# A change to a kernel

A Trainium2 kernel in raw Bass. Each change is traced through the code before it is run; then its result is given, and at the end why.

## The inputs

From the reference program:

~~~python
D_MODEL = 1024
BATCH = 1
SEQ = 128
DEPTH = 2
DEC_BATCH = 1
DEC_SEQ = 256
PAST_LEN = 128
GRID_W = 64
N_EVEN = (DEPTH + 1) // 2
N_ODD = DEPTH // 2
EPS = 1e-6
GLA_HEADS = 4
GLA_DK = D_MODEL // 16
GLA_DV = D_MODEL // 8
GLA_RANK = 16
GLA_CHUNK = 64
GLA_GATE_TAU = 16.0
GMLP_GROUPS = 4
GMLP_DIM = D_MODEL // 8
GMLP_CHUNK = 128
ATT_HEADS = 8
ATT_KV_HEADS = 2
HEAD_DIM = D_MODEL // ATT_HEADS
Q_BLOCK = 128
ROPE_THETA = 10000.0
MOE_GROUPS = 4
MOE_PER_GROUP = 8
N_EXPERTS = MOE_GROUPS * MOE_PER_GROUP
MOE_TOPK = 2
D_EXPERT = D_MODEL // 4
GLA_QK_W = GLA_HEADS * GLA_DK
GLA_V_W = GLA_HEADS * GLA_DV
GMLP_W = GMLP_GROUPS * GMLP_DIM
EVEN_SPLITS = (GLA_QK_W, 2 * GLA_QK_W, 2 * GLA_QK_W + GLA_V_W, 2 * GLA_QK_W + 2 * GLA_V_W,
               2 * GLA_QK_W + 2 * GLA_V_W + GLA_RANK, 2 * GLA_QK_W + 2 * GLA_V_W + 2 * GLA_RANK,
               2 * GLA_QK_W + 2 * GLA_V_W + 2 * GLA_RANK + GMLP_W)
EVEN_MIX = GLA_V_W + GMLP_W
ATT_Q_W = ATT_HEADS * HEAD_DIM
~~~

The reference program's inputs, by name, type and shape:

~~~text
x_prompt: float32 [1, 128, 1024]
x_sample: float32 [1, 256, 1024]
state_gla: float32 [1, 1, 2, 4, 64, 128]
cache_k: float32 [1, 1, 128, 2, 128]
cache_v: float32 [1, 1, 128, 2, 128]
c: float32 [1, 1024]
c_ctx: float32 [1024]
w_mod: float32 [2, 1024, 6144]
b_mod: float32 [2, 6144]
norm1_g: float32 [2, 1024]
norm2_g: float32 [2, 1024]
w_in_even: float32 [1, 1024, 2592]
w_gate_up: float32 [1, 2, 16, 256]
b_gate_up: float32 [1, 2, 256]
gla_norm_g: float32 [1, 128]
w_spatial: float32 [1, 4, 128, 128]
b_spatial: float32 [1, 4, 128]
w_out_even: float32 [1, 1024, 1024]
w_in_odd: float32 [1, 1024, 1536]
q_norm_g: float32 [1, 128]
k_norm_g: float32 [1, 128]
w_out_odd: float32 [1, 1024, 1024]
w_router_group: float32 [2, 1024, 4]
b_router_group: float32 [2, 4]
w_router_expert: float32 [2, 1024, 32]
b_router_expert: float32 [2, 32]
w_exp_gate: float32 [2, 32, 1024, 256]
w_exp_up: float32 [2, 32, 1024, 256]
w_exp_down: float32 [2, 32, 256, 1024]
final_norm_g: float32 [1024]
~~~

## The kernel

This version passes the check below. Parts that the changes do not touch are left out, as marked.

~~~python
from contextlib import ExitStack
import numpy as np
import concourse.bass as bass
from concourse import mybir
P = 128
D = 1024
KC = D // P
NB = 3
T = NB * P
EPS = 1e-6
COLS = 512
RING = 6
# ... lines 13 to 16 left out
GROUPS = 4
ATT_HEADS, KV_HEADS, HD = 8, 2, 128
N_EXP, PER_GROUP, MOE_GROUPS = 32, 8, 4
F_EXP = D // 4
PAIRS = N_EXP // 2
SLOTS = 32
HEAVY, LIGHT = 6, 10
PASSES = 2 * HEAVY + LIGHT
MAX_ROUNDS = T // (2 * SLOTS)
# ... lines 26 to 37 left out
def shape_constants():
# ... lines 39 to 58 left out
    return {
        "k_ident": np.eye(P, dtype=np.float32),
        "k_before": (i[:, None] < i[None, :]).astype(np.float32),
        "k_iota": np.broadcast_to(np.arange(PLACES, dtype=np.float32), (P, PLACES)).copy(),
        "k_masks": masks,
        "k_pick": pick,
        "k_rope": rope,
        "k_dest": np.concatenate([np.broadcast_to(1.0 + i[:, None, None] + (T * np.arange(2))[None, :, None] + (P * np.arange(NB))[None, None, :],
                                                  (P, 2, NB)).astype(np.float32).reshape(P, 2 * NB),
                                  np.where((i // SLOTS) % 3 == 0, 0.0, NOWHERE).astype(np.float32)[:, None]], axis=1),
    }
MOD_GROUPS = {
    "front": [(0, 1), (0, 0)],
    "even": [(0, 2)],
    "gate": [(0, 3)],
    "scale": [(0, 4)],
    "norm_1": [(0, 5)],
    "router": [(1, 0)],
    "places": [(1, 1)],
    "norm_2": [(1, 2), (1, 4)],
    "attention": [(1, 3)],
    "norm_3": [(1, 5)],
}
MODS = [m for group in MOD_GROUPS.values() for m in group]
FRONT = len(MOD_GROUPS["front"])
MOD_BANKS = {"even": (4, 4), "gate": (0, 1), "scale": (2, 3), "norm_1": (5, 3), "router": (2, 3), "places": (2, 3), "norm_2": (2, 3),
# ... lines 85 to 91 stand in the diff
    for name, chunks in MOD_GROUPS.items():
        if name == group:
            return range(start, start + len(chunks))
        start += len(chunks)
def group_of(i):
    return next(name for name in MOD_GROUPS if i in mods(name))
def weight_chunks():
    def of(group):
        return [("mod", 2 * i + half) for i in mods(group) for half in range(2)]
    first = of("front") + [("even_in", 0)]
    for step in EVEN_PLAN:
        if step == "part":
            first += of("even")
        elif step in ("v0", "g0", "vg0", "u0"):
            first.append(("even_in", {"v0": 1, "g0": 2, "vg0": 3, "u0": 4}[step]))
    first += of("gate") + of("scale") + [("even_out", n) for n in range(2)] + of("norm_1") + of("router") + of("places")
    second = of("norm_2") + [("odd_in", n) for n in range(3)] + of("attention") + [("odd_out", n) for n in range(2)] + of("norm_3")
# ... lines 109 to 127 left out
def build(nc, d, outs):
    ctx = ExitStack()
    sems = {}
    def S(name):
        if name not in sems:
            sems[name] = ctx.enter_context(nc.semaphore(name))
        return sems[name]
# ... lines 135 to 138 left out
    with ctx:
        ring = sb("ring", RING * 4096)
        x_t = sb("x", NB * D)
        h_t = sb("h", NB * D)
        ht_t = sb("ht", KC * T)
        gs_t = sb("shift_scale", 4 * D)
        gt_t = sb("gate_rows", 2 * D)
        ar = sb("arena", 11264)
        ident = sb("ident", P)
        before = sb("before", P)
# ... lines 149 to 154 left out
        cond_t = sb("cond_silu", KC * 34)
        small = sb("small", 272)
        psum = ctx.enter_context(nc.psum_tensor("psum", [P, 8, 512], F32))
        mod_rows = nc.dram_tensor("mod_rows", (2, 6, 2, D), F32, kind="Internal").ap()
        h_rows = [nc.dram_tensor(f"h_rows_{l}", (T, D), F32, kind="Internal").ap() for l in range(2)]
        X = x_t[:, :].rearrange("p (b n) -> p b n", b=NB)
        H = h_t[:, :].rearrange("p (b n) -> p b n", b=NB)
        HT = ht_t[:, :].rearrange("p (b k t) -> p b k t", b=NB, k=KC)
        GS = gs_t[:, :].rearrange("p (a s n) -> p a s n", a=2, s=2)
        GT = gt_t[:, :].rearrange("p (s n) -> p s n", s=2)
        RC = ring[:, :].rearrange("p (r k n) -> p r k n", r=RING, k=KC)
        RG = ring[:, :].rearrange("p (r e k n) -> p r e k n", r=RING, e=2, k=KC)
        RD = ring[:, :].rearrange("p (r e k n) -> p r e k n", r=RING, e=2, k=2)
        RS = ring[:, :].rearrange("p (r e n) -> p r e n", r=RING, e=2)
        def bank(b):
            return psum[:, b, :]
# ... lines 171 to 195 left out
        col_tmp, col_gain, col_shift = (vm(16, "p (k s) -> p k s", k=KC) for _ in range(3))
# ... lines 197 to 200 left out
        ATT = ve(12 * P, "p (i t) -> p i t", i=12)
        V = ve(NB * 512, "p (b n) -> p b n", b=NB)
        SG = ve(NB * 512, "p (b n) -> p b n", b=NB)
        VG = ve(NB * 512, "p (b n) -> p b n", b=NB)
        U = ve(GROUPS * T, "p (g t) -> p g t", g=GROUPS)
        u_flat = U.rearrange("p g t -> p (g t)")
        WST = ve(GROUPS * P, "p (g t) -> p g t", g=GROUPS)
        bias_raw = u_flat[0:64, 512:1024]
        cond = WST.rearrange("p g t -> p (g t)")[:, 0:KC * 2].rearrange("p (k s) -> p k s", s=2)
        WA = VG[:, 0:1, 0:256].rearrange("p o (k n) -> p (o k) n", k=KC)
# ... lines 211 to 228 left out
        BN = BB.rearrange("p c t -> p (c t)")[:, 0:12 * 8].rearrange("p (i n) -> p i n", i=12)
        UPD = [QK.rearrange("p c t -> p (c t)")[:, i * 512:(i + 1) * 512] for i in range(2)]
        vo = View(ar)
        QKV = vo(NB * 1536, "p (b n) -> p b n", b=NB)
        KT = vo(KV_HEADS * 4 * P, "p (g b t) -> p g b t", g=KV_HEADS, b=4)
        CK = vo(256)
        CV = vo(256)
        ROPE = vo(256, "p (b c n) -> p b c n", b=2, c=2)
        GQ, GK = vo(P), vo(P)
        PR0 = vo(1536)
        SQ_QK = vo(1536)
        ROPE_TMP = [SQ_QK[:, 0:512], SQ_QK[:, 512:1024], PR0[:, 0:512], PR0[:, 512:1024]]
        UPD_O = ROPE_TMP[0:2]
        QT = H[:, :, :].rearrange("p b n -> p (b n)").rearrange("p (h t) -> p h t", h=8)
        vg_ = View(gs_t)
        PR = [PR0.rearrange("p (h n) -> p h n", h=4), vg_(1536, "p (h n) -> p h n", h=4)]
# ... lines 245 to 251 stand in the diff
        WR = vx(KC * 36, "p (k n) -> p k n", k=KC)
        BR = vx(40)[0:1, 0:36]
        oh_sum = vx(4 * 32, "p (b n) -> p b n", b=4)
        def rounded_at(name, cols):
            tile = rounded(name, "arena", vx.at, cols)
            vx(cols)
            return tile
        Y_HI = rounded_at("y_top", 512)
        Y_LO = rounded_at("y_low", 512)
        in_slot = vx(6 * 2 * SLOTS, "p (i s) -> p i s", i=6)
        SGM = [vx(256, parts=2 * SLOTS) for _ in range(2)]
        HID = [vx(256, parts=2 * SLOTS) for _ in range(2)]
        to_token = [rounded_at(f"to_token_{v}", T) for v in range(2)]
        UPD_M = [vx(512) for _ in range(2)]
        key_add, key, rank, larger, light = vx(PAIRS), vx(PAIRS), vx(PAIRS), vx(PAIRS), vx(PAIRS)
        order = vx(PAIRS)
        LG = vx(NB * 36, "p (b n) -> p b n", b=NB)
        g_max, g_idx, g_sum, g_prob = vx(3), vx(3), vx(3), vx(3)
        g_tmp = vx(12, "p (b n) -> p b n", b=NB)
        e_mask = vx(NB * 32, "p (b n) -> p b n", b=NB)
        top_v = vx(NB * 8, "p (b n) -> p b n", b=NB)
        top_i = vx(NB * 8, "p (b n) -> p b n", b=NB)
        top_f = vx(NB * 2, "p (b n) -> p b n", b=NB)
        gates = vx(6, "p (j b) -> p j b", j=2)
        oh = [vx(NB * 32, "p (b n) -> p b n", b=NB) for _ in range(2)]
        rival = vx(NB * 2, "p (b n) -> p b n", b=NB)
        pos = vx(6, "p (j b) -> p j b", j=2)
        passed = vx(6 * 11, "p (i k) -> p i k", i=6)
        h32, i64 = vx(6), vx(6)
        ef, odd, slot_p, slot_c = vx(6), vx(6), vx(6), vx(6)
        rank_t, is_heavy, place_a, place_b = (vx(6) for _ in range(4))
        n_max, n_light, n_rounds, n_tmp, n_tmp2 = vx(1), vx(1), vx(1), vx(5), vx(5)
        rounds = vx(1)
        in_pair = vx(12 * PLACES, "p (i f c) -> p i f c", i=6, f=2)
# ... lines 286 to 288 left out
        in_first = vx(24, "p (i c) -> p i c", i=6)
        first_row, first_tmp = vx(4), vx(4)
        tab_tmp = vx(PLACES)
        tab = vx(3 * PLACES, "p (f c) -> p f c", f=3)
        from_row = [vx(1) for _ in range(2)]
        token = [vx(2) for _ in range(2)]
        ACC = ht_t[:, :].rearrange("p (b n) -> p b n", b=NB)
        iota32 = iota[:, 0:32]
        def col_src(j):
            name, n = CHUNKS[j]
            if name == "mod":
                l, part = MODS[n // 2]
                c = 2 * part + n % 2
                return d["w_mod"][l].rearrange("(p k) n -> p k n", k=KC)[:, :, c * COLS:(c + 1) * COLS]
            if name == "even_in":
                c = EVEN_COLS[n]
                return d["w_in_even"][0].rearrange("(k p) n -> p k n", k=KC)[:, :, c:c + COLS]
            if name == "even_out":
                return d["w_out_even"][0].rearrange("(k p) n -> p k n", k=KC)[:, :, n * COLS:(n + 1) * COLS]
            if name == "odd_in":
                return d["w_in_odd"][0].rearrange("(p k) n -> p k n", k=KC)[:, :, n * COLS:(n + 1) * COLS]
            return d["w_out_odd"][0].rearrange("(k p) n -> p k n", k=KC)[:, :, n * COLS:(n + 1) * COLS]
# ... lines 311 to 332 left out
        def _(sp):
# ... lines 334 to 338 left out
            with nc.allow_non_contiguous_dma(reason="small vectors by channel"):
                sp.dma_start(cond[:, :, 0:1].rearrange("p k s -> p (k s)"), d["c_ctx"].rearrange("(p k) -> p k", k=KC)).then_inc(S("cond_in"), 16)
                sp.dma_start(cond[:, :, 1:2].rearrange("p k s -> p (k s)"), d["c"][0].rearrange("(p k) -> p k", k=KC)).then_inc(S("cond_in"), 16)
            sp.dma_start(ident[:, :], d["k_ident"]).then_inc(S("front_small"), 16)
            sp.dma_start(pick[:, :], d["k_pick"]).then_inc(S("front_small"), 16)
            sp.dma_start(bias_rows[0:16, :], d["b_mod"][0, 0:2 * D].rearrange("(r c) -> r c", c=P)).then_inc(S("front_small"), 16)
            sp.dma_start(bias_rows[16:24, :], d["norm1_g"][0].rearrange("(r c) -> r c", c=P)).then_inc(S("front_small"), 16)
            for j in range(len(FIRST)):
                if j == 2 * FRONT + 1:
                    for r in (0, 32):
                        sp.dma_start(bias_raw[r:r + 24, :], d["b_mod"].rearrange("l (n c) -> (l n) c", c=COLS)).then_inc(S("mod_small"), 16)
                        for part in range(2):
                            gains = d[("norm1_g", "norm2_g")[part]].rearrange("l (h c) -> (l h) c", c=COLS)
                            sp.dma_start(bias_raw[r + 24 + 4 * part:r + 28 + 4 * part, :], gains).then_inc(S("mod_small"), 16)
# ... lines 353 to 355 left out
            def experts(l, before_first):
# ... lines 357 to 360 left out
                R = rounds_of(sp, l)
# ... lines 362 to 375 left out
            R = experts(0, lambda slot: used_up(sp, last_in(slot, len(FIRST))))
# ... lines 377 to 391 left out
        def _(pool):
            def load(dst, src, sem):
                pool.dma_start(dst, src).then_inc(S(sem), 16)
            def load_rows(u, part, dst, sem):
                n = dst.shape[1]
                l = u // 2
                src = mod_rows[l, 3 * (u % 2) + part[0]:3 * (u % 2) + part[1]].rearrange("a s n -> (a s n)")
                pool.dma_start(dst, src.rearrange("(o n) -> o n", o=1).broadcast_to([P, n])).then_inc(S(sem), 16)
            with nc.allow_non_contiguous_dma(reason="small vectors by channel"):
                load(WA, d["w_in_even"][0].rearrange("(k p) n -> p k n", k=KC)[:, :, A_COL:A_COL + 2 * GLA_RANK], "decay_small")
# ... lines 402 to 404 left out
            for j in range(4):
                for a in range(2):
                    rows = slice(32 * j + a * GLA_RANK, 32 * j + (a + 1) * GLA_RANK)
# ... lines 408 to 422 left out
            def load_router(l):
                with nc.allow_non_contiguous_dma(reason="router weights"):
                    load(WR[:, :, 0:4], d["w_router_group"][l].rearrange("(k p) n -> p k n", k=KC), "router_in")
                    load(WR[:, :, 4:36], d["w_router_expert"][l].rearrange("(k p) n -> p k n", k=KC), "router_in")
                    load(BR[:, 0:4], d["b_router_group"][l].rearrange("(o n) -> o n", o=1), "router_in")
                    load(BR[:, 4:36], d["b_router_expert"][l].rearrange("(o n) -> o n", o=1), "router_in")
            def store_mod(i, rows, sem):
                l, part = MODS[i]
                for half in range(2):
                    pool.dma_start(mod_rows[l, part, :, half * COLS:(half + 1) * COLS], rows[2 * half:2 * half + 2, :]).then_inc(S(sem), 16)
# ... lines 433 to 443 left out
            store_rest("even")
# ... lines 445 to 453 left out
            store_rest("gate")
            store_rest("scale")
# ... lines 456 to 461 left out
            def experts(l):
                u = 2 * l + 1
                def M(name):
                    return S(f"moe{l}_{name}")
# ... lines 466 to 470 left out
                for v in range(2):
                    pool.memset(XS[v], 0.0).then_inc(S("rows_cleared"), 1)
# ... lines 473 to 475 left out
                if l == 0:
                    store_rest("router")
# ... lines 478 to 481 left out
                def gather(q, v, static=False):
# ... lines 483 to 486 left out
                    pool.indirect_dma_start(XS[v], None, h_rows[l], bass.IndirectOffsetOnAxis(ap=from_row[v][:, 0:1].bitcast(U32), axis=0),
# ... lines 488 to 499 left out
                if l == 0:
                    store_rest("places")
# ... lines 502 to 507 left out
                R = rounds_of(pool, l)
# ... lines 509 to 515 left out
            store_rest("norm_2")
# ... lines 517 to 533 left out
            load(GS[:, 0, 0, :], d["final_norm_g"].rearrange("(o n) -> o n", o=1).broadcast_to([P, D]), "rows_in")
# ... lines 535 to 540 left out
        def _(pe):
# ... lines 542 to 545 left out
            def turn(b, first_bank, ready, count):
                pe.wait_ge(S(ready), count)
                for half in range(2):
                    for kk in range(4):
                        t = pe.transpose(psum[:, first_bank + half, kk * P:(kk + 1) * P], H[:, b, 4 * half + kk:D:KC], ident[:, :])
                    t.then_inc(S("turned"), 1)
            def turn_flat(b):
                pe.wait_ge(S("h_ready"), 2 * b + 2)
                for half in range(2):
                    for kk in range(4):
                        k = 4 * half + kk
                        t = pe.transpose(psum[:, 2 * b + half, kk * P:(kk + 1) * P], H[:, b, k * P:(k + 1) * P], ident[:, :])
                    t.then_inc(S("turned"), 1)
            def turn_for_router(u, b):
                if b > 0:
                    transposed(u, b - 1)
                for half in range(2):
                    pe.wait_ge(S("h_ready"), 2 * NB * u + 2 * b + half + 1)
                    for kk in range(4):
                        k = 4 * half + kk
                        t = pe.transpose(psum[:, ROUTER_TURN_BANK[u] + half, kk * P:(kk + 1) * P], H[:, b, k * P:(k + 1) * P], ident[:, :])
# ... lines 567 to 570 left out
            def project(to, b, w, cols=COLS):
                for k in range(KC):
                    mm = pe.matmul(psum[:, to, 0:cols], HT[:, b, k, :], w[:, k, :], start=(k == 0), stop=(k == KC - 1))
                return mm
            def project_out(first, last, w, sem):
                for c in range(first, last):
                    b, n = divmod(c, 2)
                    project(OUT_BANKS[2][c], b, w[n]).then_inc(S(sem), 1)
            def mod_products(i):
                if i < FRONT:
                    to = 6
                    if i >= 1:
                        pe.wait_ge(S("mod_part_sb"), i)
                else:
                    to, sum_bank = MOD_BANKS[group_of(i)]
                    pe.wait_ge(S("mod_part_sb"), i)
                    if (to == sum_bank or scaled(i - 1)) and i > FRONT:
                        pe.wait_ge(S("rest_row_ready"), i - FRONT)
                for half in range(2):
                    w = chunk("mod", 2 * i + half)
                    for r in range(2):
                        for j in range(4):
                            k = 4 * r + j
                            mm = pe.matmul(psum[32 * j:32 * j + 32, to, :], cond_silu[:, k, 2 - 2 * half:34 - 2 * half], w[:, k, :],
                                           start=(half == 0 and r == 0), stop=(half == 1 and r == 1))
                    mm.then_inc(S("mod_part_ps"), 1)
            def mod_sum(i):
                l, part = MODS[i]
                bias = 12 * l + 2 * part
                gain = 24 + 4 * (part // 3) + 2 * l
                pe.wait_ge(S("mod_part_sb"), i + 1)
                gain_bank, to = MOD_BANKS[group_of(i)]
# ... lines 603 to 609 left out
                pe.matmul(psum[0:4, to, :], pick[:, 0:4], parts, start=True, stop=False)
                pe.matmul(psum[0:4, to, :], pick_bias[:, 2 * bias:2 * bias + 4], mod_bias[:, :], start=False, stop=True).then_inc(S("mod_sum_ps"), 1)
            def mod_columns(i):
                pe.wait_ge(S("mod_part_sb"), i + 1)
                for kk in range(4):
                    to = psum[:, 7 - i, 0:16].rearrange("p (h k s) -> p k h s", h=2, k=4)[:, kk]
                    mm = pe.matmul(to, mod_part[i][:, kk * P:(kk + 1) * P], pick[:, 0:4], start=True, stop=True)
                mm.then_inc(S("mod_columns"), 1)
# ... lines 618 to 620 left out
            pe.transpose(psum[:, 7, 16:40], bias_rows, ident[0:24, 0:24])
# ... lines 622 to 628 left out
            for r in range(2):
                for j in range(4):
                    mm = pe.matmul(psum[32 * j:32 * j + 32, 6, 0:T], WA[:, 4 * r + j, :], HT[:, :, 4 * r + j, :], start=(r == 0), stop=(r == 1))
            mm.then_inc(S("decay_in_ps"), 1)
            def by_channel(to, w, c):
                for k in range(KC):
                    mm = pe.matmul(psum[:, to, 0:T], w[:, k, c * P:(c + 1) * P], HT[:, :, k, :], start=(k == 0), stop=(k == KC - 1))
                return mm
# ... lines 637 to 643 left out
            def scores(n):
# ... lines 645 to 651 left out
                for i in range(6):
                    for r in range(2):
                        rows = slice(64 * r, 64 * r + 64)
                        b, c = divmod(i, 2)
                        mm = pe.matmul(psum[:, 2 * r + i // 4, (i % 4) * P:(i % 4 + 1) * P], src[rows, 2 + c, b * P:(b + 1) * P],
                                       src[rows, c, b * P:(b + 1) * P], start=True, stop=True)
                mm.then_inc(S("scores_ps"), 1)
            def turn_to_end():
# ... lines 660 to 662 left out
                for a in range(2):
                    for jc in range(4):
                        t = pe.transpose(psum[:, (7, 4)[a], jc * P:(jc + 1) * P], E2[:, 2 + a, jc % 2, (jc // 2) * P:(jc // 2 + 1) * P], ident[:, :])
                    t.then_inc(S("sides_turned"), 1)
            def states():
                pe.wait_ge(S("kdt_ready"), 2)
                for a in range(2):
                    for j in range(2):
                        blk = j if a == 0 else 2 * j
                        for h in range(GLA_HEADS):
                            c, r = divmod(h, 2)
                            mm = pe.matmul(psum[64 * r:64 * r + 64, (7, 4)[a], (2 * j + c) * P:(2 * j + c + 1) * P],
                                           KDT[:, 4 * a + 2 * j + c, 64 * r:64 * r + 64], V[:, blk, h * P:(h + 1) * P], start=True, stop=True)
                mm.then_inc(S("state_ps"), 1)
# ... lines 677 to 679 left out
            even_mod = mods("even")[0]
            for step in EVEN_PLAN:
                if isinstance(step, int):
                    scores(step)
                elif step == "part":
# ... lines 685 to 688 left out
                elif step == "wst":
                    pe.wait_ge(S("q_ready"), 1)
                    pe.wait_ge(S("even_first"), 16 * 2)
                    for g in range(GROUPS):
                        t = pe.transpose(psum[:, 4, g * P:(g + 1) * P], WS_RAW[:, g, :], ident[:, :])
# ... lines 694 to 712 left out
            gate, scale = mods("gate")[0], mods("scale")[0]
            pe.wait_ge(S("att_merged"), 16)
            mod_products(gate)
            up(2, w)
            mod_sum(gate)
            mod_products(scale)
            up(3, w)
            mod_sum(scale)
            pe.wait_ge(S("states_ready"), 2)
            for b in range(NB):
                if b > 0:
                    pe.wait_ge(S("rest_row_ready"), b + 1)
                for h in range(GLA_HEADS):
                    c, r = divmod(h, 2)
                    to = psum[:, b, h * P:(h + 1) * P]
                    mm = pe.matmul(to, ATT[:, 6 * r + 2 * b + c, :], V[:, b, h * P:(h + 1) * P], start=True, stop=(b == 0))
                    if b > 0:
                        fwd = (S0 if b == 1 else S1)[:, 0, h, :]
                        bwd = (S1 if b == 1 else S0)[:, 1, h, :]
                        pe.matmul(to, E2[:, 0, c, (b - 1) * P:b * P], fwd, start=False, stop=False)
                        mm = pe.matmul(to, E2[:, 1, c, (b - 1) * P:b * P], bwd, start=False, stop=True)
                mm.then_inc(S("gla_out"), 1)
            pe.wait_ge(S("u_ready"), 4)
            pe.wait_ge(S("decay_small"), 16 * 11)
            for b in range(NB):
                to = bank((3, 7, 4)[b])
                pe.wait_ge(S("vg_normed"), b + 1)
                pe.matmul(to, ones[0:1, :], spatial_bias, start=True, stop=False)
                for g in range(GROUPS):
                    mm = pe.matmul(to[:, g * P:(g + 1) * P], VG[:, b, g * P:(g + 1) * P], WST[:, g, :], start=False, stop=(g == GROUPS - 1))
                mm.then_inc(S("spatial_ps"), 1)
            def out_part(c, first):
                b, n = divmod(c, 2)
                for k in range(4) if first else range(4, KC):
                    mm = pe.matmul(bank(OUT_BANKS[0][c]), HT[:, b, k, :], w[n][:, k, :], start=(k == 4), stop=(k == 3))
                if first:
                    mm.then_inc(S("even_out_ps"), 1)
            def turn_out(b):
                pe.wait_ge(S("o_ready"), b + 1)
                for k in range(4):
                    t = pe.transpose(psum[:, b, k * P:(k + 1) * P], H[:, b, k * P:(k + 1) * P], ident[:, :])
# ... lines 754 to 777 left out
            def experts(l):
                u = 2 * l + 1
                def M(name):
                    return S(f"moe{l}_{name}")
                pe.wait_ge(S("router_in"), 16 * 4 * (l + 1))
                def logits(b):
                    transposed(u, b)
                    to = psum[:, 7, b * 36:(b + 1) * 36]
                    for k in range(KC):
                        pe.matmul(to, HT[:, b, k, :], WR[:, k, :], start=(k == 0), stop=False)
                    return pe.matmul(to, ones[0:1, :], BR, start=False, stop=True)
# ... lines 789 to 796 left out
                if l == 0:
                    mod_products(mods("router")[0])
# ... lines 799 to 801 left out
                for a in range(NB):
                    mm = pe.matmul(psum[:, 6, (a + 1) * 32:4 * 32], ones[:, :], oh_sum[:, a:a + 1, :].broadcast_to([P, NB - a, 32]),
                                   start=False, stop=(a == NB - 1))
                mm.then_inc(S("routing_ps"), 1)
                if l == 0:
                    mod_sum(mods("router")[0])
                    mod_products(mods("places")[0])
                pe.wait_ge(S("routing_sb"), 3 * l + 2)
                for i in range(6):
                    for side in range(2):
                        rows = slice(2 * SLOTS * side, 2 * SLOTS * (side + 1))
                        mm = pe.matmul(psum[rows, 5, 0:4], in_slot[:, i, :], in_first[:, i, :], start=(i == 0), stop=(i == 5))
                mm.then_inc(S("routing_ps"), 1)
                if l == 0:
                    mod_sum(mods("places")[0])
                pe.wait_ge(S("routing_sb"), 3 * l + 3)
                for i in range(6):
                    for side in range(2):
# ... lines 820 to 838 stand in the diff
                                    mm.then_inc(M("back_ps"), 1)
                def results_of(q):
                    pe.wait_ge(M("y_top"), q + 3)
                    pe.wait_ge(M("y_low"), q + 3)
                    pe.wait_ge(M("to_token"), q + 2)
                    pe.wait_ge(M("added"), q * 6 + 12)
                def one_pass(r, p):
                    q = r * PASSES + p
                    v = p % 2
                    heavy = p < 2 * HEAVY
                    place = p // 2 if heavy else p - HEAVY
                    u = place % 2
                    new_weights = not heavy or p % 2 == 0
                    def weights_in(a):
                        slot = 3 * u + a
                        pe.wait_ge(S(f"{('first', 'second')[l]}_in_{slot}"), (r * PAIRS + (place - u)) * 8 + 16 + landed[slot])
                    if new_weights:
                        weights_in(0)
                        weights_in(1)
                    pe.wait_ge(M("x_sb"), q + 1)
                    pe.wait_ge(M("hidden"), q + 2)
                    if l == 0 and p == 0:
                        pe.wait_ge(S("rest_row_ready"), mods("places")[0] - FRONT + 1)
                    for k in range(KC):
# ... lines 863 to 869 stand in the diff
                    if p == 0:
                        pe.wait_ge(S("table_ready"), 2 * l + 2)
                        pe.wait_ge(S("rows_cleared"), 7 * l + 7)
                    results_of(q - 1)
                    combine(q - 1, 1 - v, range(0, 2))
                    pe.wait_ge(M("hidden"), q + 3)
                    pe.sem_inc(S("pe_waited"), 1)
                    for k in range(2):
                        t = pe.transpose(psum[:, 2, 256 + 2 * SLOTS * k:256 + 2 * SLOTS * (k + 1)], HID[v][:, k:256:2], ident[0:2 * SLOTS, 0:2 * SLOTS])
                    t.then_inc(M("hidden_ps"), 1)
                    combine(q - 1, 1 - v, range(2, 3))
                    pe.wait_ge(M("hidden_t"), q + 1)
                    if new_weights:
                        weights_in(2)
                    for k in range(2):
                        for n in range(2):
                            for e in range(2):
                                to = 2 * SLOTS * n + SLOTS * e
                                mm = pe.matmul(psum[to:to + SLOTS, 4, :], HTS[v][:, k, SLOTS * e:SLOTS * (e + 1)],
                                               RD[:, 3 * u + 2, e, k, n * 512:(n + 1) * 512], start=(k == 0), stop=(k == 1))
                    mm.then_inc(M("down"), 1)
                part_ = (FIRST, SECOND)[l]
                start_ = l * len(FIRST)
                landed = [16 * sum(slot_of(start_ + j) == slot for j in range(len(part_))) for slot in range(RING)]
                pe.sem_inc(M("back_ps"), 6)
                pe.sem_inc(M("hidden_ps"), 2)
                pe.sem_inc(M("down"), 2)
                pe.wait_ge(S("rest_row_ready"), mods(f"norm_{u}")[0] - FRONT + 1)
                turn_rows(0, 0)
                R = rounds_of(pe, l)
                with pe.Fori(0, R) as r:
                    for p in range(PASSES):
                        one_pass(r, p)
                last = R * PASSES - 1
                results_of(last)
                combine(last, 1, range(0, NB))
                return last
            last = experts(0)
            gate, gain = mods("norm_2")
            mod_products(gate)
            pe.wait_ge(S("moe0_added"), last * 6 + 14)
            mod_sum(gate)
            mod_products(gain)
            w = chunk("odd_in", 0)
            for b in range(NB):
                if b > 0:
                    transposed(2, b - 1)
                turn(b, 0, "h_ready", 2 * NB * 2 + 2 * b + 2)
                transposed(2, b)
                project(4 + b, b, w).then_inc(S("odd_in_ps"), 1)
                if b == 0:
                    mod_sum(gain)
            w = chunk("odd_in", 1)
            pe.wait_ge(S("rest_row_ready"), gain - FRONT + 1)
            for b in range(NB):
                project((7, 2, 3)[b], b, w).then_inc(S("odd_in_ps"), 1)
            w = chunk("odd_in", 2)
            for i in range(6):
                part, b = divmod(i, 3)
                if i < 4:
                    pe.wait_ge(S("qkv_ready"), i + 1)
                cols = slice(256 * part, 256 * part + 256)
# ... lines 932 to 939 left out
            for g in range(KV_HEADS):
                t = pe.transpose(psum[:, 7, g * P:(g + 1) * P], CK[:, g * P:(g + 1) * P], ident[:, :])
            t.then_inc(S("sides_turned"), 1)
            def turn_heads(to, b, cols, heads):
                for h in range(heads):
                    t = pe.transpose(to[:, h * P:(h + 1) * P], QKV[:, b, cols + h * P:cols + (h + 1) * P], ident[:, :])
                return t
            for half in range(2):
# ... lines 948 to 950 left out
                for b in range(NB):
                    turn_heads(bank(3 * half + b), b, 512 * half, 4).then_inc(S("heads_turned"), 1)
            pe.wait_ge(S("heads_t_ready"), 1)
            pe.wait_ge(S("qk_normed"), 3)
            for b in range(NB):
                t = turn_heads(psum[:, 6 + b // 2, (b % 2) * 256:(b % 2) * 256 + 256], b, D, KV_HEADS)
                if b >= 1:
                    t.then_inc(S("heads_turned"), 1)
            def att_scores(i):
# ... lines 960 to 964 left out
                for hh in range(4):
                    mm = pe.matmul(psum[:, hh, 0:keys.shape[1] * P], QT[:, 4 * g + hh, b * P:(b + 1) * P], keys, start=True, stop=True)
                    if hh % 2 == 1:
                        mm.then_inc(S("att_scores_ps"), 1)
            def turn_probs(i):
# ... lines 970 to 972 left out
                for kb in range(1 if i < 2 else 3):
                    for hh in range(4):
                        t = pe.transpose(psum[:, 4 + kb, hh * P:(hh + 1) * P], PR[i % 2][:, hh, kb * P:(kb + 1) * P], ident[:, :])
                t.then_inc(S("probs_turned"), 1)
            def att_values(i):
# ... lines 978 to 982 left out
                for kb in range(blocks):
# ... lines 984 to 987 left out
                    mm = pe.matmul(bank(7), vals, PT[:, kb, :], start=(kb == 0), stop=(kb == blocks - 1))
                mm.then_inc(S("probs_t_used"), 1)
# ... lines 990 to 1003 left out
        def att_out(act, i):
            b, g = divmod(i, 2)
            act.wait_ge(S("probs_t_used"), i + 1)
            act.copy(OT[:, b, 4 * g:4 * g + 4, :], bank(7).rearrange("p (h t) -> p h t", h=4)).then_inc(S("att_out_ready"), 1)
        @block.scalar
        def _(act):
            def norm_block(u, b):
                for n in range(2):
# ... lines 1012 to 1015 left out
                    cols = slice(n * 512, (n + 1) * 512)
                    a = act.activation(H[:, b, cols], X[:, b, cols], ACT.Square, scale=D ** -0.5, accum_out=ss[:, 2 * b + n:2 * b + n + 1])
# ... lines 1018 to 1023 left out
            def mod_part_copy(i):
                act.wait_ge(S("mod_part_ps"), 2 * i + 2)
                act.copy(rest_buffers(i)[0], bank(MOD_BANKS[group_of(i)][0])).then_inc(S("mod_part_sb"), 1)
            def mod_row_copy(i):
                part_bank, sum_bank = MOD_BANKS[group_of(i)]
                _, rows, gains = rest_buffers(i)
                act.wait_ge(S("mod_sum_ps"), i - FRONT + 1)
                if scaled(i):
                    act.copy(gains, psum[0:4, part_bank, :])
                    act.activation(rows, psum[0:4, sum_bank, :], ACT.Identity, bias=1.0).then_inc(S("rest_row_ready"), 1)
                else:
                    act.copy(rows, psum[0:4, sum_bank, :]).then_inc(S("rest_row_ready"), 1)
# ... lines 1036 to 1039 left out
            def ht_block(u, b, both=True):
                first_bank = 0 if u == 2 else ROUTER_TURN_BANK[u]
                for half in range(2 if both else 1):
                    act.wait_ge(S("turned"), 6 * TURNS.index(u) + 2 * b + half + 1)
                    act.copy(HT[:, b, 4 * half:4 * half + 4, :],
                             bank(first_bank + half).rearrange("p (k t) -> p k t", k=4)).then_inc(S(("ht_top", "ht_low")[half]), 1)
# ... lines 1046 to 1052 left out
            for i in range(FRONT):
                act.wait_ge(S("mod_part_ps"), 2 * i + 2)
                act.copy(mod_part[i], bank(6)).then_inc(S("mod_part_sb"), 1)
            act.wait_ge(S("columns_ready"), 1)
            for b in range(NB):
                s = min(b, 1)
                act.wait_ge(S("turned"), 2 * b + 1)
                for k in range(4):
                    a = act.activation(HT[:, b, k, :], psum[:, 2 * b, k * P:(k + 1) * P], ACT.Identity, bias=col_shift[:, k, s:s + 1], scale=col_gain[:, k, s:s + 1])
                a.then_inc(S("ht_top"), 1)
            act.wait_ge(S("decay_in_ps"), 1)
            act.copy(AT, psum[:, 6, 0:T]).then_inc(S("decay_in_ready"), 1)
            def evacuate(name, dst, b):
                act.wait_ge(S(f"{name}_ps"), b + 1)
                act.copy(dst[:, b, :], bank(5 + b)).then_inc(S(f"{name}_ready"), 1)
# ... lines 1068 to 1072 left out
            act.activation(EZ, EZ, ACT.Exp, scale=-1.0).then_inc(S("z_logs"), 1)
# ... lines 1074 to 1076 left out
            def level_exp(n):
                act.wait_ge(S("decays_ready"), n)
                act.activation(EX[(n - 1) % 2], EX[(n - 1) % 2], ACT.Exp, scale=1.0 / GLA_TAU).then_inc(S("decays_exp"), 1)
            def to_end_exps():
                act.wait_ge(S("sums_ready"), 1)
                act.activation(E2[:, 0], BF[:, :, P:T], ACT.Exp, scale=1.0 / GLA_TAU)
                act.activation(E2[:, 1], BB[:, :, P:T], ACT.Exp, scale=1.0 / GLA_TAU)
                act.activation(E2[:, 2:4], E2[:, 2:4], ACT.Exp, scale=1.0 / GLA_TAU)
                act.activation(dec_f.rearrange("p (c o) -> p c o", o=1), BF[:, :, 2 * P - 1:2 * P], ACT.Exp, scale=1.0 / GLA_TAU)
                act.activation(dec_b.rearrange("p (c o) -> p c o", o=1), BB[:, :, 2 * P:2 * P + 1], ACT.Exp, scale=1.0 / GLA_TAU).then_inc(S("to_end_exp"), 1)
# ... lines 1087 to 1089 left out
            even_mod = mods("even")[0]
            for step in EVEN_PLAN:
# ... lines 1092 to 1099 left out
                elif step == "part":
# ... lines 1101 to 1103 left out
                elif step == "kdt":
                    inverse_root("ln", ln_v, ln_rs)
                    for a in range(2):
                        act.wait_ge(S("sides_turned"), a + 2)
                        act.copy(KDT[:, 4 * a:4 * a + 4, :].rearrange("p i t -> p (i t)"), bank((7, 4)[a])).then_inc(S("kdt_ready"), 1)
# ... lines 1109 to 1119 left out
            gate, scale = mods("gate")[0], mods("scale")[0]
            mod_part_copy(gate)
            up(2)
            mod_row_copy(gate)
            mod_part_copy(scale)
            up(3)
            mod_row_copy(scale)
# ... lines 1127 to 1133 left out
            for b in range(NB):
                act.wait_ge(S("o_turned"), b + 1)
                act.copy(HT[:, b, 0:4, :], bank(b).rearrange("p (k t) -> p k t", k=4)).then_inc(S("o_ht"), 1)
            def experts(l):
                u = 2 * l + 1
                def M(name):
                    return S(f"moe{l}_{name}")
                def store_rows(b):
                    act.wait_ge(S("h_ready"), 2 * NB * u + 2 * b + 2)
                    act.dma_start(h_rows[l][b * P:(b + 1) * P, :], H[:, b, :]).then_inc(S("h_stored"), 16)
                norm_block(u, 0)
                norm_block(u, 1)
                ht_block(u, 0)
                store_rows(0)
                norm_block(u, 2)
                ht_block(u, 1)
                store_rows(1)
                mod_part_copy(mods(f"norm_{u}")[0])
                ht_block(u, 2, both=False)
                store_rows(2)
                mod_row_copy(mods(f"norm_{u}")[0])
                act.wait_ge(S("router_sub"), l + 1)
                act.activation(g_tmp, g_tmp, ACT.Exp)
                act.activation(rival[:, :, 0:1], rival[:, :, 1:2], ACT.Exp).then_inc(S("router_exp"), 1)
                if l == 0:
                    mod_copies(mods("router"))
# ... lines 1160 to 1166 stand in the diff
                    last_of_pair = p >= 2 * HEAVY or p % 2 == 1
                    act.wait_ge(M("gate_up"), q + 1)
                    if last_of_pair:
                        act.sem_inc(M("gate_up_used"), 1)
                    act.wait_ge(M("hidden"), q + 1)
                    act.activation(SGM[v], psum[2 * SLOTS:4 * SLOTS, 2, 0:256], ACT.Silu).then_inc(M("gated"), 1)
                    x_copy(q + 1)
                    act.wait_ge(M("token_looked_up"), q * 2 + 2)
                    act.wait_ge(M("back_ps"), q * 6 + 12)
                    act.wait_ge(M("down"), q + 3)
                    if last_of_pair:
                        act.sem_inc(M("down_used"), 1)
                    act.activation(Y_HI, bank(4), ACT.Copy, scale=token[v][:, 1:2]).then_inc(M("y_top"), 1)
                act.sem_inc(M("y_top"), 2)
                x_copy(0)
                R = rounds_of(act, l)
# ... lines 1183 to 1186 left out
            gate, gain = mods("norm_2")
            mod_part_copy(gate)
            norm_block(2, 0)
            mod_row_copy(gate)
# ... lines 1191 to 1197 left out
            for i in range(12):
                act.wait_ge(S("odd_in_ps"), i + 1)
                if i < 6:
                    n, b = divmod(i, 3)
                    act.copy(QKV[:, b, n * 512:(n + 1) * 512], bank((4, 5, 6, 7, 2, 3)[i])).then_inc(S("qkv_ready"), 1)
# ... lines 1203 to 1205 left out
                part, b = divmod(i - 6, 3)
                act.copy(QKV[:, b, D + 256 * part:D + 256 * part + 256], psum[:, (4 + i - 6) % 8, 0:256]).then_inc(S("qkv_ready"), 1)
# ... lines 1208 to 1213 left out
            act.copy(KT[:, :, 1, :], psum[:, 7, 0:256].rearrange("p (g t) -> p g t", g=2)).then_inc(S("heads_t_ready"), 1)
            for i in range(6):
                half, b = divmod(i, 3)
                act.wait_ge(S("heads_turned"), i + 1)
                act.copy(QT[:, 4 * half:4 * half + 4, b * P:(b + 1) * P],
                         bank(i).rearrange("p (h t) -> p h t", h=4)).then_inc(S("heads_t_ready"), 1)
            act.wait_ge(S("heads_turned"), 7)
            act.copy(KT[:, :, 0:3:2, :], bank(6).rearrange("p (b g t) -> p g b t", b=2, g=2)).then_inc(S("heads_t_ready"), 1)
            act.wait_ge(S("heads_turned"), 8)
            act.copy(KT[:, :, 3, :], psum[:, 7, 0:256].rearrange("p (g t) -> p g t", g=2)).then_inc(S("heads_t_ready"), 1)
            for i in range(6):
# ... lines 1225 to 1227 left out
                for hh in range(4):
                    if hh % 2 == 0:
                        act.wait_ge(S("max_ready"), 2 * i + hh // 2 + 1)
                    a = act.activation(PR[i % 2][:, hh, 0:n], psum[:, hh, 0:n], ACT.Exp, bias=att_max[:, i, hh:hh + 1],
                                       scale=HD ** -0.5, accum_out=att_sum[:, i, hh:hh + 1])
# ... lines 1233 to 1241 left out
        def _(dve):
# ... lines 1243 to 1261 left out
            def norm_apply(u, b):
# ... lines 1263 to 1271 left out
                for n in range(2):
                    cols = slice(n * 512, (n + 1) * 512)
                    link(dve.scalar_tensor_tensor(H[:, b, cols], X[:, b, cols], root, GS[:, 1, s, cols], ALU.mult, ALU.mult))
                    dve.tensor_tensor(H[:, b, cols], H[:, b, cols], GS[:, 0, s, cols], ALU.add).then_inc(S("h_ready"), 1)
            def ht_low(u, b, at):
                dve.wait_ge(S("turned"), 6 * TURNS.index(u) + 2 * b + 2)
                dve.tensor_copy(HT[:, b, 4:8, :], bank(at).rearrange("p (k t) -> p k t", k=4)).then_inc(S("ht_low"), 1)
            def update(u, ps, buf):
                dve.wait_ge(S("gate_in"), 16 * (u + 1))
                for c in range(6):
                    b, n = divmod(c, 2)
                    cols = slice(n * 512, (n + 1) * 512)
                    dve.wait_ge(S(ps), c + 1)
                    link(dve.tensor_tensor(buf[n], bank(OUT_BANKS[u][c]), GT[:, min(b, 1), cols], ALU.mult))
# ... lines 1286 to 1294 left out
            def over_streams(cols):
                return cols.rearrange("p (k s) -> p k s", s=1).broadcast_to([P, KC, 2])
            def found_columns(at):
                return psum[:, at, 0:16].rearrange("p (k s) -> p k s", k=KC)
# ... lines 1299 to 1323 left out
            for c in range(2):
                for b in range(NB):
                    blk = slice(b * P, (b + 1) * P)
# ... lines 1327 to 1351 left out
            def merge(n):
# ... lines 1353 to 1355 left out
                for r in range(2):
                    att = ATT[:, 6 * r:6 * r + 6, :]
                    if n == 0:
                        eye = ident[:, :].rearrange("p (o t) -> p o t", o=1).broadcast_to([P, 6, P])
# ... lines 1360 to 1374 left out
            for n in range(1, 8):
# ... lines 1376 to 1380 left out
                if n == 1:
                    dve.wait_ge(S("sides_turned"), 1)
                    dve.tensor_copy(WST.rearrange("p g t -> p (g t)"), bank(4)).then_inc(S("spatial_ready"), 1)
# ... lines 1384 to 1406 left out
            for a_ in range(2):
                for h in range(GLA_HEADS):
                    c, r = divmod(h, 2)
                    rows = slice(64 * r, 64 * r + 64)
# ... lines 1411 to 1422 left out
            for b in range(NB):
                heads = slice(4 * b, 4 * b + 4)
# ... lines 1425 to 1428 left out
                for h in range(GLA_HEADS):
                    cols = slice(h * P, (h + 1) * P)
# ... lines 1431 to 1433 left out
                dve.tensor_tensor(HT[:, b, 4:8, :], bank((3, 7, 4)[b]).rearrange("p (g t) -> p g t", g=GROUPS), U[:, :, b * P:(b + 1) * P],
                                  ALU.mult).then_inc(S("ob_ready"), 1)
            update(0, "even_out_ps", UPD)
            def experts(l):
                u = 2 * l + 1
                def M(name):
                    return S(f"moe{l}_{name}")
# ... lines 1441 to 1445 left out
                dve.sem_inc(M("added"), 6)
# ... lines 1447 to 1492 left out
                dve.scalar_tensor_tensor(slot_p, odd, float(SLOTS), p6, ALU.mult, ALU.add)
                link(dve.scalar_tensor_tensor(passed, p6.rearrange("p (i k) -> p i k", k=1).broadcast_to(shape), 1.0 / SLOTS, after_half, ALU.mult, ALU.is_ge))
                link(dve.tensor_reduce(h32, passed, AX.X, ALU.add))
                dve.scalar_tensor_tensor(slot_c, ef, 2.0, h32, ALU.mult, ALU.add)
                link(dve.scalar_tensor_tensor(slot_p, h32, -float(SLOTS), slot_p, ALU.mult, ALU.add))
# ... lines 1498 to 1501 left out
                dve.tensor_tensor(in_slot, across(2 * SLOTS), along(slot_p, 2 * SLOTS), ALU.is_equal)
# ... lines 1503 to 1551 left out
                dve.scalar_tensor_tensor(n_tmp, n_max.broadcast_to([P, MAX_ROUNDS - 1]), 0.5 / SLOTS, more, ALU.mult, ALU.is_gt)
                link(dve.scalar_tensor_tensor(n_tmp2, n_light.broadcast_to([P, MAX_ROUNDS - 1]), 1.0 / SLOTS, more, ALU.mult, ALU.is_gt))
# ... lines 1554 to 1568 left out
                def add_half(q, c):
                    b, n = divmod(c, 2)
                    dve.wait_ge(M("back_ps"), q * 6 + (13 + c))
                    acc = ACC[:, b, n * 512:(n + 1) * 512]
                    dve.tensor_tensor(acc, acc, bank(BACK_BANKS[c]), ALU.add).then_inc(M("added"), 1)
# ... lines 1574 to 1576 left out
                    return v.rearrange("p (f o) -> p f o", o=1)
                def lookup(q, v):
                    dve.wait_ge(M("back_ps"), q * 6 + 6)
                    dve.wait_ge(M("y_top"), q + 1)
                    dve.wait_ge(M("y_low"), q + 1)
                    dve.tensor_copy(one(token[v][:, 0:1]), column(0, q)).then_inc(M("token_looked_up"), 1)
                    dve.tensor_copy(one(token[v][:, 1:2]), column(2, q)).then_inc(M("token_looked_up"), 1)
                    dve.wait_ge(M("token_looked_up"), q * 2 + 2)
                    for b in range(NB):
                        a = dve.tensor_scalar(to_token[v][:, b * P:(b + 1) * P], iota[:, 0:P], float(b * P), token[v][:, 0:1],
                                              ALU.add, ALU.is_equal)
                    a.then_inc(M("to_token"), 1)
                def one_pass(r, p):
                    q = r * PASSES + p
                    v = p % 2
                    lookup(q, v)
                    dve.wait_ge(M("gated"), q + 1)
# ... lines 1594 to 1604 stand in the diff
                dve.wait_ge(S("table_ready"), 2 * l + 2)
                dve.wait_ge(S("rows_cleared"), 7 * (l + 1))
                R = rounds_of(dve, l)
                with dve.Fori(0, R) as r:
                    for p in range(PASSES):
                        one_pass(r, p)
                last = R * PASSES - 1
                dve.wait_ge(M("added"), last * 6 + 12)
                dve.wait_ge(S("gate_in"), 16 * (u + 1))
                def update_block(b):
                    dve.wait_ge(M("added"), last * 6 + (14 + 2 * b))
                    for n in range(2):
                        cols = slice(n * 512, (n + 1) * 512)
                        link(dve.tensor_tensor(UPD_M[n], ACC[:, b, cols], GT[:, min(b, 1), cols], ALU.mult))
                        dve.tensor_tensor(X[:, b, cols], X[:, b, cols], UPD_M[n], ALU.add).then_inc(S("x_updated"), 1)
                add_half(last, 0)
                add_half(last, 1)
                update_block(0)
                add_half(last, 2)
                add_half(last, 3)
                norm_block(u + 1, 0)
                add_half(last, 4)
                add_half(last, 5)
# ... lines 1628 to 1698 left out
~~~

## The check

Each version is built for the chip and then run in the instruction-level simulator with its race detector on. The run must end, and the outputs must be finite and agree with the reference within bounds. A version can fail by a data race, a semaphore race, a deadlock, NaN or inf, wrong values, a read of memory that it has not written, or a refusal by the build. The simulator fills memory that was never written with NaN and refuses most reads of bytes that still belong to an earlier tile.

## Change 1, to the kernel above

~~~diff
--- before.py
+++ after.py
@@ -85,7 +85,8 @@
              "attention": (2, 3), "norm_3": (0, 1)}
 OUT_BANKS = {0: (5, 6, 3, 7, 4, 0), 2: (6, 7, 0, 1, 2, 3)}
 ROUTER_TURN_BANK = {1: 1, 3: 4}
-BACK_BANKS = (6, 3, 1, 7, 5, 6)
+BACK_BANKS = (6, 3, 5, 7, 6, 3)
+X_BANKS = (0, 1)
 EVEN_PLAN = ["v0", 0, "v1", "wst", 1, "v2", 2, "g0", 3, "g1", 4, "g2", 5, "part", "vg0", 6, "sum", "vg1", 7, "vg2", "u0", "kdt", "u1", "states"]
 def mods(group):
     start = 0
@@ -245,7 +246,7 @@
         PT = vg_(1536, "p (k n) -> p k n", k=3)
         OT = HT
         vx = View(ar)
-        XT = vx(KC * 2 * SLOTS, "p (k s) -> p k s", k=KC)
+        XT = vx(KC * 2 * SLOTS, "p (e k s) -> p e k s", e=2, k=KC)
         HTS = [vx(4 * SLOTS, "p (k s) -> p k s", k=2) for _ in range(2)]
         vx(256)
         XS = [vx(D) for _ in range(2)]
@@ -820,19 +821,19 @@
                         rows = slice(2 * SLOTS * side, 2 * SLOTS * (side + 1))
                         mm = pe.matmul(psum[rows, 7, 0:2 * PLACES], in_slot[:, i, :], in_pair[:, i], start=(i == 0), stop=(i == 5))
                 mm.then_inc(S("routing_ps"), 1)
-                both_sides = ident[:, :].rearrange("p (a s) -> p a s", a=4)[:, 0:4:3, :]
                 def turn_rows(q, v):
                     pe.wait_ge(M(f"gathered_{v}"), (q - v) * 8 + 16)
                     pe.sem_inc(S("pe_waited"), 1)
                     for k in range(KC):
-                        t = pe.matmul(psum[:, 0, 2 * SLOTS * k:2 * SLOTS * (k + 1)], XS[v][:, k:D:KC], both_sides, start=True, stop=True)
+                        for n, side in zip(X_BANKS, (slice(0, SLOTS), slice(3 * SLOTS, 4 * SLOTS))):
+                            t = pe.transpose(psum[:, n, SLOTS * k:SLOTS * (k + 1)], XS[v][side, k:D:KC], ident[side, side])
                     t.then_inc(M("x_ps"), 1)
                 def combine(q, v, blocks):
                     for b in blocks:
                         for part, rows in enumerate((Y_HI, Y_LO)):
                             for n in range(2):
-                                if b == NB - 1 and part == 0 and n == 1:
-                                    pe.wait_ge(M("added"), q * 6 + 13)
+                                if b == NB - 1 and part == 0:
+                                    pe.wait_ge(M("added"), q * 6 + (13 + n))
                                 side = slice(2 * SLOTS * n, 2 * SLOTS * (n + 1))
                                 mm = pe.matmul(bank(BACK_BANKS[2 * b + n]), to_token[v][side, b * P:(b + 1) * P], rows[side, :], start=(part == 0), stop=(part == 1))
                                 if part == 1:
@@ -863,7 +864,7 @@
                         for a in range(2):
                             for e in range(2):
                                 to = 2 * SLOTS * (1 - a) + SLOTS * e
-                                mm = pe.matmul(psum[to:to + SLOTS, 2, 0:256], XT[:, k, SLOTS * e:SLOTS * (e + 1)], RG[:, 3 * u + a, e, k, :],
+                                mm = pe.matmul(psum[to:to + SLOTS, 2, 0:256], XT[:, e, k, :], RG[:, 3 * u + a, e, k, :],
                                                start=(k == 0), stop=(k == KC - 1))
                     mm.then_inc(M("gate_up"), 1)
                     turn_rows(q + 1, 1 - v)
@@ -1160,7 +1161,7 @@
                     mod_copies(mods("places"))
                 def x_copy(q):
                     act.wait_ge(M("x_ps"), q + 1)
-                    act.copy(XT.rearrange("p k s -> p (k s)"), bank(0)).then_inc(M("x_sb"), 1)
+                    act.copy(XT.rearrange("p e k s -> p e (k s)"), psum[:, X_BANKS[0]:X_BANKS[1] + 1, 0:KC * SLOTS]).then_inc(M("x_sb"), 1)
                 def one_pass(r, p):
                     q = r * PASSES + p
                     v = p % 2
@@ -1594,11 +1595,12 @@
                     dve.wait_ge(M("hidden_ps"), q + 1)
                     dve.tensor_tensor(HID[v], SGM[v], psum[0:2 * SLOTS, 2, 0:256], ALU.mult).then_inc(M("hidden"), 1)
                     dve.wait_ge(M("added"), q * 6 + 6)
-                    add_half(q - 1, 0)
+                    for c in range(2):
+                        add_half(q - 1, c)
                     dve.wait_ge(M("hidden_ps"), q + 3)
                     dve.wait_ge(M("down"), q + 1)
                     dve.tensor_copy(HTS[v].rearrange("p k s -> p (k s)"), psum[:, 2, 256:256 + 4 * SLOTS]).then_inc(M("hidden_t"), 1)
-                    for c in range(1, 6):
+                    for c in range(2, 6):
                         add_half(q - 1, c)
                     dve.wait_ge(M("y_top"), q + 3)
                     dve.scalar_tensor_tensor(Y_LO, bank(4), token[v][:, 1:2], Y_HI, ALU.mult, ALU.subtract).then_inc(M("y_low"), 1)
~~~

### Trace

**Step 1. The hunks.**
1. `BACK_BANKS` goes from `(6, 3, 1, 7, 5, 6)` to `(6, 3, 5, 7, 6, 3)`; `X_BANKS = (0, 1)` is new.
2. `XT` keeps `KC * 2 * SLOTS` = 512 columns and becomes `p e k s`.
3. PE: `both_sides` goes. `turn_rows` makes two 32-row transposes per k, into banks 0 and 1. In `combine`, both halves of the last block now wait, on `added` q*6+13 and q*6+14.
4. PE: the gate/up product reads `XT[:, e, k, :]`.
5. Act: `x_copy` reads columns 0:256 of banks 0 and 1.
6. DVE: `add_half` c=1 moves ahead of the `hidden_ps` wait.

**Step 2. Are the new transposes legal and equivalent?** For side 0:32 and side 96:128, `XS[v][side, k:D:KC]` is [32, 128], `ident[side, side]` is a 32×32 identity on the same partitions, and the output is [128, 32] in columns 32k:32k+32. At k=7 the columns end at 256, inside a 2 KiB bank. Start partitions 0 and 96 are allowed tile rows. The two row tiles may run at once, and the Trainium skill's PSUM page says that different row tiles must not access one bank at the same time. `zip(X_BANKS, ...)` gives each tile its own bank, so this holds. Only the last transpose carries `x_ps`; the TensorE page has matmuls complete in program order, so the count covers all sixteen.

**Step 3. Does the layout agree from writer to reader?** Bank n holds side e=n at column 32k+s. The copy sends [128, 2, 256] to `p e (k s)`, so `XT[:, e, k, s]` is row s of side e. The old operand `XT[:, k, SLOTS * e:SLOTS * (e + 1)]` held the same rows. Sizes are 2*256 = 512 on both sides. ScalarE may read PSUM, and the errata page allows several banks in one read. The values are right.

**Step 4. Who used bank 1 before `turn_rows(0, 0)`?** For l=0, `ROUTER_TURN_BANK[1]` = 1 puts the upper half of each turned H block there, and Act copies it out under `ht_top`. `logits(b)` calls `transposed(u, b)` before its matmuls; its body is left out, but its name and position make it the wait on those copies. For l=1, `norm_3` is (0, 1), so bank 1 holds a sum row; `pe.wait_ge(S("rest_row_ready"), mods(f"norm_{u}")[0] - FRONT + 1)` stands directly before `turn_rows(0, 0)`, and the Act copy reading bank 1 is the one that increments it. In the loop, `turn_rows(q + 1, ...)` follows `pe.wait_ge(M("x_sb"), q + 1)`, so banks 0 and 1 have been copied out. Bank 1 is sound here.

**Step 5. Bank 5 now takes c=2.** Its earlier content is the `in_first` product, in columns 0:4. The first gather's indices derive from that product, and `turn_rows(0, 0)` waits on `gathered_0`; pass 0 also waits on `table_ready`. The reads precede `combine(-1, ...)`.

**Step 6. Counts inside the loop.** `dve.sem_inc(M("added"), 6)` starts `added` at 6, so pass q begins at 6q+6.
- Pass 0: `combine(-1)` for block 2 waits on 7 for bank 6 (c=0 read) and 8 for bank 3 (c=1 read). DVE reaches 7 and 8 after adding c=0 and c=1.
- Pass 1: the waits are 13 and 14; DVE begins at 12.
- Middle pass q=5: 37 and 38, from 36.

`results_of(q - 1)` waits on 6q+6 before c=0 and c=1 are rewritten, so c=4 and c=5 of the previous pass have been read from banks 6 and 3. In the loop, bank reuse is guarded.

**Step 7. Can the moved `add_half` deadlock?** DVE needs `back_ps` 6q+7 and 6q+8. PE produces these in `combine(q - 1, 1 - v, range(0, 2))`, before `pe.wait_ge(M("hidden"), q + 3)`, and DVE increments `hidden` earlier in its pass. PE then emits `hidden_ps` before block 2's waits on `added`. There is no cycle.

**Step 8. After the loop, who else writes banks 3 and 6?** PE finishes with `combine(last, 1, range(0, NB))`. That writes c=4 into bank 6 and, newly, c=5 into bank 3, after `added` reaches last*6+13 and last*6+14. For l=0 the code goes on:

`mod_products(gate)`
`pe.wait_ge(S("moe0_added"), last * 6 + 14)`
`mod_sum(gate)`

`MOD_BANKS["norm_2"]` is (2, 3), so the products go to bank 2 and `mod_sum(gate)` writes `psum[0:4, 3, :]` with `start=True`. Does the count last*6+14 still cover every reader of bank 3?

**Step 9. The tail on DVE with numbers.** At loop exit `added` is last*6+12. `add_half(last, 0)` gives +13 and `add_half(last, 1)` gives +14, which reads bank 3 for c=1. Next come `update_block(0)`, c=2 and c=3 (+16), `norm_block(u + 1, 0)`, c=4 (+17) and c=5 (+18). With the old tuple c=5 lay in bank 6 and bank 3 was free at +14, so the wait fitted exactly. With the new tuple `add_half(last, 5)` reads `bank(BACK_BANKS[5])` = bank 3 at the step that makes +18. PE passes its wait at +14, four additions early.

**Step 10. Does something else hold `mod_sum(gate)` back?** It waits on `mod_part_sb` i+1, which Act raises in `mod_part_copy(gate)`, its first printed step after the experts; that depends on `mod_part_ps` from PE. Neither depends on DVE's c=5. Lines 603 to 609 inside `mod_sum` are left out, but they are shared by every index and the printed wait on `moe0_added` is the one written for this reuse. In fact PE's own `combine` has already waited for +14, so the printed wait adds nothing beyond that. No printed line orders the write behind the read of c=5.

**Step 11. Effect.** PE writes partitions 0:4, columns 0:512 of bank 3, while DVE reads all 128 partitions of that bank later or at the same time. Quadrant 0 is shared, so this is an unordered write against a read, and also a possible bank collision. If PE wins, four rows of the last block's second half receive modulation values in place of the last pass's contribution.

**Step 12. Remaining places.** `turn(b, 0, ...)` for u=2 reuses banks 0 and 1; Act's last `x_copy` precedes its `norm_block(2, 0)` in program order, and the `h_ready` wait follows from it. `project(4 + b, ...)` into banks 5 and 6 waits for block b's normalised rows, made after that block's additions; block 1 covers c=2 in bank 5, and block 2 covers c=4 in bank 6. For l=1, no modulation group remains after the experts.

**Step 13. Weighing.** The loop, the transposes and the layout hold. The fault is in unchanged code: the wait `last * 6 + 14` was sized for bank 3 holding c=1 only. The missing order exists on every schedule, so the race detector should report it before wrong values are compared. The forecast is a data race on PSUM bank 3 between `mod_sum(gate)` and `add_half(last, 5)`.

Verdict before the run: it fails with a data race (chance of passing: 4 in 100).

### Result

The version failed with a data race.

~~~text
PsumBankConflict: PSUM bank conflict (core 0): DVE READ(psum) and the earlier PE WRITE(psum) both use PSUM bank 3, partitions 0-31, and nothing orders them: the earlier instruction is PE instruction #2214 and engine DVE is only synchronized with PE instructions through #2213.
Prior Instruction I-3766 :  PE Matmult wait:S[rest_row_ready]>=6 out=[dt.float32@psum_set+1536:[[4096, 4], [1, 512]]] in=[dt.float32@ring_set+4096:[[24576, 128], [1, 512]], dt.float32@pick_set:[[68, 128], [1, 4]]] start_tensor_calc=True stop_tensor_calc=False tile_size=(128, 32) tile_position=(0, 0) 
Current Instruction I-9985 : DVE TensorTensor wait:S[moe0_back_ps]>=R[DVE_tmp_9982] out=[dt.float32@ht_set+2560:[[3072, 128], [1, 512]]] in=[dt.float32@ht_set+2560:[[3072, 128], [1, 512]], dt.float32@psum_set+1536:[[4096, 128], [1, 512]]] op=AluOpType.add  update:S[moe0_added]++1
~~~

## Trying a fix

Step 9 found this: PE's write to psum_set+1536 is `mod_sum(gate)` in bank 3; DVE's ht_set+2560 read is c=5, counted at +18. Exchanging banks 3 and 5 makes c=2 the last reader of bank 3, so +15 suffices, before DVE's `norm_block(u + 1, 0)`.

~~~diff
--- before.py
+++ after.py
@@ -86,5 +86,5 @@
 OUT_BANKS = {0: (5, 6, 3, 7, 4, 0), 2: (6, 7, 0, 1, 2, 3)}
 ROUTER_TURN_BANK = {1: 1, 3: 4}
-BACK_BANKS = (6, 3, 5, 7, 6, 3)
+BACK_BANKS = (6, 5, 3, 7, 6, 5)
 X_BANKS = (0, 1)
 EVEN_PLAN = ["v0", 0, "v1", "wst", 1, "v2", 2, "g0", 3, "g1", 4, "g2", 5, "part", "vg0", 6, "sum", "vg1", 7, "vg2", "u0", "kdt", "u1", "states"]
@@ -909,5 +909,5 @@
             gate, gain = mods("norm_2")
             mod_products(gate)
-            pe.wait_ge(S("moe0_added"), last * 6 + 14)
+            pe.wait_ge(S("moe0_added"), last * 6 + 15)
             mod_sum(gate)
             mod_products(gain)
~~~

The wait at +15 covers c=2, now the only combine result in bank 3. Halves c=1 and c=5 share bank 5 under the same guards. `project(4 + b, ...)` writes bank 5 only for block 1, whose rows DVE makes after c=5. A plain wait for +18 could close a cycle if left-out Pool loads follow the norm_2 store; +15 needs nothing from `norm_block(u + 1, 0)`. The main risk is a left-out use of bank 5 or a second, hidden fault. Chance of passing: 88 in 100.

The patched version passed the check.

The run confirms that no conflict remains in the simulator; the patched version was not run on a chip. The patch cures the fault: c=2 is the last read of bank 3, and +15 counts it. It keeps the whole change except that banks 3 and 5 are exchanged in three entries of `BACK_BANKS`, and gives up the overlap of `mod_sum(gate)` with `update_block(0)`. That block 1's rows follow c=5 rests on left-out lines, as does the possible cycle at +18, which no run tested.

## Why change 1 failed

The deciding rule is in the message, and the PSUM page of the Trainium skill agrees: two engines touching one bank and quadrant must be ordered, whichever columns they use.

Before the change bank 3 held c=1 alone, so +14 covered its only late read.

A chip could be harmed too (not run): the page gives a `PSUM_COLLISION` for an overlap, and an early PE write replaces rows 0 to 3 that DVE still has to add.

The trace in hindsight. The forecast was right. Steps 8 and 9 decided it.

Step 4 rested on the left-out body of `transposed`, step 5 on unseen lines between the `in_first` product and the first gather, step 10 on the unseen lines of `mod_sum`, and step 12 on the left-out DVE lines that follow `add_half(last, 5)`. The message settles step 10: it says that nothing orders the two instructions, and the only wait it shows on the matmul, `rest_row_ready`>=6, does not depend on DVE's c=5.

The patched version keeps the new transposes, the `XT` layout and the loop waits, which supports steps 2, 3, 6 and 7 in the simulator.

To carry over. When a table of PSUM banks is reshuffled, list every later writer of each bank, also outside the loop and in unchanged lines, and recount whether its semaphore threshold covers the last read of every index now mapped to that bank.
